# A change to a kernel

A Trainium2 kernel in Tile for eight cores. Each change is traced through the code before it is run; then its result is given, and at the end why.

## The inputs

From the reference program:

~~~python
D_MODEL = 1024
BATCH = 1
SEQ = 1024
DEPTH = 2
HEAD_DIM = 64
N_HEADS_A = 8
N_HEADS_B = 8
W_A = N_HEADS_A * HEAD_DIM
W_B = N_HEADS_B * HEAD_DIM
DILATED_PAIRS = ((128, 1), (512, 4), (2048, 16))
DSW_BLOCK = 64
GRID_W = 64
NA_ROWS = 8
NA_COLS = 16
NA_COL_BLOCK = 16
NA_COL_REGION = NA_COL_BLOCK + NA_COLS
N_HEADS_C = D_MODEL // (2 * HEAD_DIM)
DIFF_BLOCK = 128
D_FF = -(-8 * D_MODEL // (3 * 256)) * 256
RMS_EPS = 1e-6
SUBLN_EPS = 1e-5
kernel_name = "hybrid_dilated_natten_diffattn_encoder"
_drawn_inputs = setup_float32
def setup_float32(seed: int = 0) -> dict:
    key = jax.random.key(0)
    ks = jax.random.split(key, 24)
    f32 = jnp.float32
    def w(k, shape, fan_in):
        return jax.random.normal(k, shape, f32) * fan_in ** -0.5
    def gain(k, n):
        return 1.0 + 0.02 * jax.random.normal(k, (n,), f32)
    D = D_MODEL
    WC = N_HEADS_C * 2 * HEAD_DIM
    return {
        "x": jax.random.normal(ks[0], (BATCH, SEQ, D), f32),
        "a0_norm": gain(ks[1], D),
        "a0_w_in": w(ks[2], (D, 3 * W_A + 3 * W_B), D),
        "a0_w_out": w(ks[3], (W_A + W_B, D), W_A + W_B),
        "a0_rpb": 0.1 * jax.random.normal(ks[4], (N_HEADS_B, 2 * NA_ROWS - 1, 2 * NA_COLS - 1), f32),
        "f0_norm": gain(ks[5], D),
        "f0_w_gate": w(ks[6], (D, D_FF), D),
        "f0_w_up": w(ks[7], (D, D_FF), D),
        "f0_w_down": w(ks[8], (D_FF, D), D_FF),
        "a1_norm": gain(ks[9], D),
        "a1_w_qkv": w(ks[10], (D, 3 * WC), D),
        "a1_w_out": w(ks[11], (WC, D), WC),
        "a1_lam_q1": 0.1 * jax.random.normal(ks[12], (HEAD_DIM,), f32),
        "a1_lam_k1": 0.1 * jax.random.normal(ks[13], (HEAD_DIM,), f32),
        "a1_lam_q2": 0.1 * jax.random.normal(ks[14], (HEAD_DIM,), f32),
        "a1_lam_k2": 0.1 * jax.random.normal(ks[15], (HEAD_DIM,), f32),
        "a1_subln": gain(ks[16], 2 * HEAD_DIM),
        "f1_norm": gain(ks[17], D),
        "f1_w_gate": w(ks[18], (D, D_FF), D),
        "f1_w_up": w(ks[19], (D, D_FF), D),
        "f1_w_down": w(ks[20], (D_FF, D), D_FF),
        "final_norm": gain(ks[21], D),
    }
def setup_float32(seed=0):
    import zlib
    import numpy as np
    out = dict(_drawn_inputs(seed))
    spreads = {}
    factors = {'a0_norm': 5.161,
     'a0_rpb': 4.173,
     'f0_norm': 2.894,
     'a1_norm': 3.099,
     'a1_lam_q2': 200.0,
     'a1_subln': 26.054,
     'f1_norm': 14.59,
     'final_norm': 20.719}
    for name, (base, spread) in spreads.items():
        noise = np.random.default_rng([zlib.crc32(name.encode()), seed]).standard_normal(out[name].shape)
        drawn = base * np.exp(spread * noise) if base else spread * noise
        out[name] = __import__('jax').numpy.asarray(drawn.astype(out[name].dtype))
    for name, factor in factors.items():
        out[name] = (out[name] * factor).astype(out[name].dtype)
    return out
def setup_inputs():
    return {k: jnp.asarray(v).astype(jnp.bfloat16) for k, v in setup_float32(0).items()}
~~~

## The kernel

This version passes the check below.

~~~python
import math
from contextlib import ExitStack
import numpy as np
import concourse.bass as bass
from concourse import mybir
from concourse.kernels.custom_comms.mesh import tile_mesh_allgather_device, tile_mesh_alltoall_device
A = mybir.AluOpType
F = mybir.ActivationFunctionType
X = mybir.AxisListType.X
BF, F16, F32 = mybir.dt.bfloat16, mybir.dt.float16, mybir.dt.float32
GROUPS = [list(range(8))]
MESH = ("core_a", "core_b", "hbm")
NEG = -30000.0
WB = 12
OUTSTANDING = 3
LAM_INIT = 0.8 - 0.6 * math.exp(-0.3 * 1)
KT_RANGE = [(0, 3), (0, 3), (0, 4), (1, 5), (2, 6), (3, 7), (4, 7), (4, 7)]
def input_shard_spec():
    return {"a0_rpb": (MESH, None, None)}
def _strips():
    d = np.abs(np.arange(1920)[None, :] - 896 - np.arange(128)[:, None]).astype(np.float64)
    cnt = (d <= 64).astype(float) + ((d % 4 == 0) & (d <= 256)) + (d % 16 == 0)
    sa, sc = [], []
    for h in range(8):
        slope = 2.0 ** (-(h + 1))
        sa.append(np.where(cnt > 0, -slope * d + np.log(np.maximum(cnt, 1)), NEG))
        sc.append(-slope * d)
    return np.stack(sa).astype(np.float16), np.stack(sc).astype(np.float16)
def _masks():
    c = np.arange(64)
    wc = np.clip(c - 8, 0, 48)
    ok = (c[None, :] >= wc[:, None]) & (c[None, :] < wc[:, None] + 16)
    col = np.where(ok, 0.0, NEG)
    col = np.concatenate([col, col], 0)
    r2 = np.arange(128) // 64
    e = np.arange(5)[:, None, None] - 2
    dr = 2 * e + np.arange(2)[None, :, None] - r2[None, None, :]
    row = np.where((dr >= -4) & (dr <= 3), 0.0, NEG)
    row = np.broadcast_to(row.transpose(2, 0, 1)[:, :, :, None], (128, 5, 2, 64)).reshape(128, 640)
    return col.astype(np.float16), row.astype(np.float16)
def kernel(tc, ins, outs):
    nc = tc.nc
    sa_np, sc_np = _strips()
    col_np, row_np = _masks()
    c_sa = nc.inline_tensor(sa_np)
    c_sc = nc.inline_tensor(sc_np)
    c_col = nc.inline_tensor(col_np)
    c_row = nc.inline_tensor(row_np)
    c_id = nc.inline_tensor(np.eye(128, dtype=np.float16))
    consts = dict(sa=c_sa, sc=c_sc, col=c_col, row=c_row, id=c_id)
    ET = mybir.EngineType
    with ExitStack() as st:
        pools = (st.enter_context(tc.sbuf_pool(name="cst", bufs=1)), st.enter_context(tc.sbuf_pool(name="wp", bufs=1)),
                 st.enter_context(tc.sbuf_pool(name="act", bufs=1)), st.enter_context(tc.sbuf_pool(name="sc", bufs=2)),
                 st.enter_context(tc.psum_pool(name="ps", bufs=1)))
        with tc.manual_schedule(engines={ET.PE, ET.Activation, ET.DVE, ET.SP, ET.Pool}):
            _body(tc, ins, outs, consts, *pools)
def _body(tc, ins, outs, consts, cst, wp, ap, sp, ps):
    nc = tc.nc
    V, S, T, G = nc.vector, nc.scalar, nc.tensor, nc.gpsimd
    scratch = nc.dram_tensor("rpb_scratch", [64, 15 * 127], BF)
    pid = nc.sync.partition_id()
    def big(shape, dt, name):
        return ps.tile(shape, dt, name=name, tag="big", bufs=2)
    def small(shape, dt, name):
        return ps.tile(shape, dt, name=name, tag="small", bufs=4)
    stream = []
    gate = [None]
    def sync_dep(a, b):
        tc.add_manual_dep(a.ins, b.ins.name, mybir.DependencyInfo(mybir.DependencyClass.Sync, mybir.DependencyReason.DATA), reason="stream")
    def push(out, in_, chain=True):
        d = nc.sync.dma_start(out=out, in_=in_)
        if chain and len(stream) >= OUTSTANDING:
            sync_dep(d, stream[-OUTSTANDING])
        if gate[0] is not None:
            sync_dep(d, gate[0])
            gate[0] = None
        stream.append(d)
        return d
    def wtile(name, dt=BF, shape=(128, 8, 512)):
        return wp.tile(list(shape), dt, name=name, tag="w", bufs=WB)
    def load_cols(name, src, c0, n=512):
        t = wtile(name)
        for h in range(2):
            push(t[:, 4 * h:4 * h + 4, 0:n], src[h * 512:(h + 1) * 512, c0:c0 + n].rearrange("(k p) f -> p k f", p=128))
        return t
    def load_rows(name, src, r0, n=512):
        t = wtile(name)
        tv = t[:].rearrange("p (c h) f -> p c (h f)", c=4)
        for c in range(0, n // 128, 2):
            push(tv[:, c:c + 2, :], src[r0 + c * 128:r0 + (c + 2) * 128, :].rearrange("(c p) f -> p c f", p=128))
        return t
    ones = cst.tile([1, 1], F32, name="ones")
    G.memset(ones[:], 1.0)
    onesb = cst.tile([128, 1], BF, name="onesb")
    G.memset(onesb[:], 1.0)
    mhalf = cst.tile([128, 8], F32, name="mhalf")
    G.memset(mhalf[:], -0.5)
    warm = cst.tile([128, 512], BF, name="warm")
    V.memset(warm[:], 0.0)
    wps = small([128, 512], F32, "wps")
    def spin(t, n):
        for i in range(n):
            T.matmul(t[:, 0:512], lhsT=warm[:, 0:128], rhs=warm[:], start=True, stop=True)
    spin(wps, 6)
    idf = cst.tile([128, 128], F16, name="idf")
    S.dma_start(out=idf[:], in_=consts["id"][:, :])
    grow0 = cst.tile([8, 128], BF, name="grow0")
    S.dma_start(out=grow0[:], in_=ins["a0_norm"].rearrange("(k p) -> k p", p=128))
    act0 = cst.tile([1, 2], F32, name="act0")
    S.activation(act0[:, 0:1], ones[:], F.Exp)
    hT0 = [wtile(f"hT0{h}", F16, (128, 8, 8, 64)) for h in range(2)]
    class Gathers:
        def __init__(self, dsts):
            self.dsts, self.inc = dsts, {}
            self.cm = tc.collective(replica_groups=GROUPS, shared_outs=list(dsts), sems=len(dsts))
            self.cc = self.cm.__enter__()
        def send(self, i, src, pattern):
            with tc.spectator_scope("gather", notify=False):
                self.inc[i] = self.cc.remote_dma_broadcast_einops(self.dsts[i], src, remote_sem=self.cc.sems[i], repeat=pattern)
        def wait(self, i):
            with tc.spectator_scope("gather", notify=False):
                self.cc.wait_inc(self.cc.sems[i], self.inc[i], acquire=[self.dsts[i]])
        def close(self):
            self.cm.__exit__(None, None, None)
    ag0 = Gathers([t[:] for t in hT0])
    xown = ap.tile([128, 1024], BF, name="xown")
    for h in range(2):
        push(xown[h * 64:h * 64 + 64, :], ins["x"][0, bass.ds(pid * 64 + h * 512, 64), :], False)
    w0 = wtile("w0", BF, (128, 8, 6, 64))
    for j in (1, 0, 2):
        for hf in range(2):
            push(w0[:, :, 2 * j + hf, :],
                 ins["a0_w_in"][:, bass.ds(pid * 64 + (3 * hf + j) * 512, 64)].rearrange("(k p) f -> p k f", p=128), False)
    rp = sp.tile([64, 15, 127], BF, name="rp", tag="bB1")
    G.memset(rp[:], 0.0)
    rsrc = ins["a0_rpb"]
    G.dma_start(out=rp[:, :, 48:79], in_=bass.AP(rsrc[0].tensor, rsrc[0].offset, [[0, 64], [31, 15], [1, 31]]))
    push(scratch[:, :], rp[:].rearrange("p a b -> p (a b)"), False)
    def late_loads(after):
        gate[0] = after
        push(colm[:], consts["col"][:, :], False)
        push(rowm[:], consts["row"][:, :], False)
        for r2 in range(2):
            push(graw[r2 * 64:(r2 + 1) * 64], bass.AP(sten, 63 + (1 - r2) * 127, [[L - 1, 64], [127, 14], [1, 64]]), False)
        push(stripA[:], consts["sa"][bass.ds(pid, 1), :, :].rearrange("o p f -> (o p) f"), False)
        for i, n in enumerate(gnames):
            push(grow[8 * i:8 * i + 8, :], ins[n].rearrange("(k p) -> k p", p=128), False)
        push(grow[24:25, :], ins["a1_subln"][:].unsqueeze(0), False)
        for i, n in enumerate(("a1_lam_q1", "a1_lam_k1", "a1_lam_q2", "a1_lam_k2")):
            push(lamv[:, i, :], ins[n][:].unsqueeze(0).to_broadcast([128, 64]), False)
    stripA = cst.tile([128, 1920], F16, name="stripA")
    grow = cst.tile([25, 128], BF, name="grow")
    gnames = ("f0_norm", "a1_norm", "f1_norm")
    colm = cst.tile([128, 64], F16, name="colm")
    rowm = cst.tile([128, 640], F16, name="rowm")
    graw = cst.tile([128, 14, 64], BF, name="graw")
    L = 15 * 127
    sten = scratch[:, :].tensor
    lamv = cst.tile([128, 4, 64], BF, name="lamv")
    idb = cst.tile([128, 128], BF, name="idb")
    V.tensor_copy(idb[:], idf[:])
    id32 = cst.tile([128, 128], F32, name="id32")
    V.tensor_copy(id32[:], idf[:])
    pg0 = small([128, 8], BF, "pg0")
    T.transpose(pg0[:], grow0[:], idb[0:8, 0:8])
    gall = cst.tile([128, 33], F32, name="gall")
    gains = {n: gall[:, 8 * i:8 * i + 8] for i, n in enumerate(("a0_norm",) + gnames)}
    subl = cst.tile([128, 1], F32, name="subl")
    def rstd_of(ss, n, eps, tag, width=1):
        ms = sp.tile([128, width], F32, name=f"ms_{tag}")
        G.tensor_scalar(ms[:], ss, 1.0 / n, eps, A.mult, A.add)
        r = sp.tile([128, width], F32, name=f"rstd_{tag}")
        G.tensor_tensor(r[:], ms[:], mhalf[:, 0:width], A.pow)
        return r
    def a2a(src, shape, name, dt=F16):
        dst = ap.tile(shape, dt, name=name, tag=name[:-1])
        tile_mesh_alltoall_device(tc, dst[:], src[:], replica_groups=GROUPS)
        return dst
    x = ap.tile([128, 2, 8, 64], F32, name="x")
    class OutProj:
        def __init__(self, RY, wo, tag):
            self.RY, self.wo, self.first = RY, wo, None
            self.yp = small([128, 8, 64], F32, f"yp{tag}")
        def mm(self, m0, m1):
            for m in range(m0, m1):
                for r in range(8):
                    q = T.matmul(self.yp[:, m, :], lhsT=self.wo[m // 4][:, r, (m % 4) * 128:(m % 4) * 128 + 128], rhs=self.RY[:, r, :],
                                 start=(r == 0), stop=(r == 7))
                    self.first = self.first or q
    def add_half(yp, h, scale=1.0):
        V.scalar_tensor_tensor(x[:, h], yp, scale, x[:, h], A.mult, A.add)
    def make_hT(hT, h, pre):
        V.tensor_tensor(hT[:, :, h * 64:h * 64 + 64], x[:, h], gains[f"{pre}_norm"].unsqueeze(2).to_broadcast([128, 8, 64]), A.mult)
    def rstd_sq(src):
        sq = sp.tile([128, 8, 64], BF, name="sq")
        S.activation(sq[:], src, F.Square)
        return sq
    def rstd_half(src, tag, dup=1, psf=small):
        return rstd_ss(rstd_sq(src), tag, dup, psf)
    def rstd_ss(sq, tag, dup=1, psf=small):
        n = 64 * dup
        pr = psf([128, 8], F32, f"ssp{tag}")
        for k in range(8):
            for d in range(dup):
                T.matmul(pr[d * 64:d * 64 + 64, 0:1], lhsT=sq[:, k, :], rhs=onesb[:], start=(k == 0), stop=(k == 7))
        ms = sp.tile([128, 1], F32, name="msh")
        V.tensor_scalar(ms[0:n], pr[0:n, 0:1], 1.0 / 1024, 1e-6, A.mult, A.add)
        rs = sp.tile([128, 1], F32, name="rsh", bufs=4)
        G.tensor_tensor(rs[0:n], ms[0:n], mhalf[0:n, 0:1], A.pow)
        return rs
    def row_half(rs, rows, h, tag, scales, psf=small):
        pr = psf([128, 64], F32, f"rowp{tag}")
        T.matmul(pr[:], lhsT=rs[0:64, 0:1].to_broadcast([64, 128]), rhs=id32[0:64, 0:64], start=True, stop=True)
        for row, sc in zip(rows, scales):
            S.activation(row[:, h * 64:h * 64 + 64], pr[:], F.Copy, scale=sc)
    class Ffn:
        SIZES = [512] * 5 + [256]
        def __init__(self, pre, tag, pdt, pscale):
            self.pre, self.tag, self.pdt, self.pscale = pre, tag, pdt, pscale
            self.w = {}
            self.todo = [(k, j) for j in range(6) for k in "gud"]
            self.hT = ap.tile([128, 8, 128], F16, name=f"hTf{tag}", tag="hT", bufs=2)
            self.row = sp.tile([128, 128], F32, name=f"row{tag}", tag="row")
            self.rowu = self.row if pscale == 1.0 else sp.tile([128, 128], F32, name=f"rowu{tag}", tag="rowu", bufs=1)
            self.pr, self.ps, self.pend, self.yp, self.started = {}, {}, [], None, set()
        def load(self, n):
            for k, j in self.todo[:n]:
                sz, nm = self.SIZES[j], f"{self.pre}{k}{j}"
                if k == "d":
                    self.w[k, j] = load_rows(nm, ins[f"{self.pre}_w_down"], j * 512, sz)
                else:
                    self.w[k, j] = load_cols(nm, ins[f"{self.pre}_w_{'gate' if k == 'g' else 'up'}"], j * 512, sz)
            self.todo = self.todo[n:]
        def prep(self, h):
            make_hT(self.hT, h, self.pre)
        def rows(self, h, rs, psf=small):
            if self.pscale == 1.0:
                row_half(rs, [self.row], h, f"f{self.tag}{h}", [1.0], psf)
            else:
                row_half(rs, [self.row, self.rowu], h, f"f{self.tag}{h}", [1.0, 1.0 / self.pscale], psf)
        def geom(self, h):
            return (128, slice(0, 128)) if h is None else (64, slice(h * 64, h * 64 + 64))
        def mm(self, j, h=None):
            m = self.SIZES[j] // 128
            nt, ts = self.geom(h)
            self.ps[j, h] = []
            for k in "gu":
                p = small([128, 4, nt], F32, f"{k}{self.tag}{j}{h}")
                for c in range(m):
                    for kc in range(8):
                        T.matmul(p[:, c, :], lhsT=self.w[k, j][:, kc, c * 128:(c + 1) * 128], rhs=self.hT[:, kc, ts], start=(kc == 0), stop=(kc == 7))
                self.ps[j, h].append(p)
        def ev(self, j, h=None):
            m = self.SIZES[j] // 128
            nt, ts = self.geom(h)
            g, u = self.ps[j, h]
            t1 = sp.tile([128, 4, nt], F32, name="t1")
            V.tensor_tensor(t1[:, 0:m, :], g[:, 0:m, :], self.row[:, ts].unsqueeze(1).to_broadcast([128, m, nt]), A.mult)
            sg = sp.tile([128, 4, nt], F32, name="sg")
            S.activation(sg[:, 0:m, :], t1[:, 0:m, :], F.Silu)
            V.tensor_tensor(sg[:, 0:m, :], sg[:, 0:m, :], self.rowu[:, ts].unsqueeze(1).to_broadcast([128, m, nt]), A.mult)
            pr = sp.tile([128, 4, nt], self.pdt, name=f"pr{self.tag}", tag="pr", bufs=5)
            V.tensor_tensor(pr[:, 0:m, :], u[:, 0:m, :], sg[:, 0:m, :], A.mult)
            self.pr[j, h] = pr
            self.pend.append((j, h))
        def flush(self, n=1):
            for j, h in self.pend[:n]:
                self.down(j, h)
            self.pend = self.pend[n:]
        def unit(self, j, h=None):
            old = len(self.pend)
            self.mm(j, h)
            self.ev(j, h)
            if old:
                self.flush()
        def down(self, j, h=None):
            if self.yp is None:
                self.yp = big([128, 8, 128], F32, f"fy{self.tag}")
            m = self.SIZES[j] // 128
            ts = slice(0, 128) if h is None else slice(h * 64, h * 64 + 64)
            wdj = self.w["d", j][:].rearrange("p (c h) f -> p c (h f)", c=4)
            for c in range(m):
                for o in range(8):
                    st_ = o // 4 not in self.started
                    self.started.add(o // 4)
                    T.matmul(self.yp[:, o, ts], lhsT=wdj[:, c, o * 128:(o + 1) * 128], rhs=self.pr[j, h][:, c, :],
                             start=st_, stop=(j == 5 and c == m - 1), skip_group_check=True)
        def out(self, h):
            return self.yp[:, :, h * 64:h * 64 + 64]
    def second_half(f, op, pre):
        add_half(op.yp[:], 1)
        f.prep(1)
        f.mm(pre, 0)
        rs = rstd_half(x[:, 1], f"f{f.tag}1", psf=big)
        f.ev(pre, 0)
        f.mm(0, 1)
        f.rows(1, rs, big)
        f.ev(0, 1)
        f.load(18)
        f.flush()
        for j in range(1, pre + 1):
            f.unit(j, 1)
            f.flush()
    def enter_ffn(f, op, RY, wo):
        add_half(op.yp[:], 0)
        f.prep(0)
        sq = rstd_sq(x[:, 0])
        S.activation(act0[:, 0:1], ones[:], F.Silu)
        f.mm(0, 0)
        rs = rstd_ss(sq, f"f{f.tag}0", psf=big)
        op1 = OutProj(RY, wo, f"a{f.tag}1")
        op1.mm(0, 3)
        gate[0] = op1.first
        f.rows(0, rs, big)
        op1.mm(3, 8)
        f.ev(0, 0)
        second_half(f, op1, 1)
    QK0 = ap.tile([128, 2, 1024], F16, name="QK0", tag="RQ")
    xt = small([128, 8, 128], BF, "xt")
    for k in range(8):
        T.transpose(xt[:, k, :], xown[:, k * 128:(k + 1) * 128], idb[:])
    ss0 = sp.tile([128, 2], F32, name="ss0")
    junk = sp.tile([128, 1024], BF, name="sqjunk", tag="pA")
    S.activation(junk[:, 0:512], xown[:, 0:512], F.Square, accum_out=ss0[:, 0:1])
    V.tensor_tensor_reduce(junk[:, 512:1024], xown[:, 512:1024], xown[:, 512:1024], 1.0, 0.0, A.mult, A.add, ss0[:, 1:2])
    ms0 = sp.tile([128, 1], F32, name="ms0")
    V.tensor_scalar(ms0[:], ss0[:, 1:2], 1.0 / 1024, 1e-6, A.mult, A.add)
    V.scalar_tensor_tensor(ms0[:], ss0[:, 0:1], 1.0 / 1024, ms0[:], A.mult, A.add)
    V.tensor_copy(gall[:, 0:8], pg0[:])
    rs0 = sp.tile([128, 1], F32, name="rs0")
    G.tensor_tensor(rs0[:], ms0[:], mhalf[:, 0:1], A.pow)
    rowp0 = small([128, 128], F32, "rowp0")
    T.matmul(rowp0[:], lhsT=rs0[:, 0:1].to_broadcast([128, 128]), rhs=id32[:], start=True, stop=True)
    hg0 = [sp.tile([128, 8, 64], F32, name="hg") for h in range(2)]
    for h in range(2):
        V.tensor_tensor(hg0[h][:], xt[:, :, h * 64:h * 64 + 64], gains["a0_norm"].unsqueeze(2).to_broadcast([128, 8, 64]), A.mult)
    for h in range(2):
        hn = ap.tile([128, 8, 64], F16, name=f"hn0{h}", tag=f"hn{h}")
        q = V.tensor_tensor(hn[:], hg0[h][:], rowp0[:, h * 64:h * 64 + 64].unsqueeze(1).to_broadcast([128, 8, 64]), A.mult)
        ag0.send(h, hn[:], "R p k t -> S p k R t")
    late_loads(q)
    for h in range(2):
        ag0.wait(h)
    ag0.close()
    hT0 = [t[:].rearrange("p k r t -> p k (r t)") for t in hT0]
    for h in range(2):
        S.copy(x[:, h], xt[:, :, h * 64:h * 64 + 64])
    spin(wps, 13)
    def proj0(h, j):
        acc = small([128, 512], F32, f"qk0{h}{j}")
        for kc in range(8):
            q = T.matmul(acc[:], lhsT=w0[:, kc, 2 * j:2 * j + 2, :].rearrange("p a d -> p (a d)"), rhs=hT0[h][:, kc, :],
                         start=(kc == 0), stop=(kc == 7))
            if h == 1 and j == 1 and kc == 0:
                gate[0] = q
        if j:
            V.tensor_copy(QK0[:, j, h * 512:h * 512 + 256], acc[:, 0:256])
            S.copy(QK0[:, j, h * 512 + 256:h * 512 + 512], acc[:, 256:512])
        else:
            S.activation(QK0[:, j, h * 512:(h + 1) * 512], acc[:], F.Copy, scale=0.125)
    proj0(0, 1)
    proj0(0, 0)
    pg = small([128, 25], BF, "pg")
    T.transpose(pg[:], grow[:], idb[0:25, 0:25])
    gB = cst.tile([128, 896], F16, name="gB")
    V.tensor_tensor(gB[:].rearrange("p (j k) -> p j k", k=64), graw[:], colm[:].unsqueeze(1).to_broadcast([128, 14, 64]), A.add)
    gM = cst.tile([128, 640], F16, name="gM")
    V.tensor_tensor(gM[:], gB[:, 128:768], rowm[:], A.add)
    proj0(1, 1)
    V.tensor_copy(gall[:, 8:33], pg[:])
    V.tensor_scalar(subl[:], gall[:, 32:33], 1.0 - LAM_INIT, None, A.mult)
    wo0 = []
    for i in range(2):
        t = wtile(f"wo0{i}")
        for hf in range(2):
            push(t[hf * 64:hf * 64 + 64],
                 ins["a0_w_out"][hf * 512:(hf + 1) * 512, i * 512:(i + 1) * 512].rearrange("(r p) n -> p r n", p=64))
        wo0.append(t)
    f0 = Ffn("f0", 0, F16, 16.0)
    f0.load(10)
    V0 = ap.tile([128, 8, 128], F16, name="V0", tag="RV")
    YT = [ap.tile([128, 8, 64], F16, name=f"YT0{h}", tag=f"YT{h}") for h in range(2)]
    sAs, sBs, st2s, bAs, bBs, pAs, pBs, ys0 = ({} for _ in range(8))
    def s0A(b):
        sAs[b] = sA = big([128, 1024], F32, f"sA{b}")
        st2s[b] = sp.tile([128, 4], F32, name="st2", bufs=4)
        for half in range(2):
            T.matmul(sA[:, half * 512:(half + 1) * 512], lhsT=QK0[0:64, 0, b * 128:(b + 1) * 128],
                     rhs=QK0[0:64, 1, half * 512:(half + 1) * 512], start=True, stop=True)
    def s0B(b):
        lo, hi = KT_RANGE[b]
        sBs[b] = sB = big([128, 1024], F32, f"sB{b}")
        for half in range(2):
            k0 = lo + half * 4
            k1 = min(hi + 1, k0 + 4)
            if k1 > k0:
                T.matmul(sB[:, half * 512:half * 512 + (k1 - k0) * 128], lhsT=QK0[64:128, 0, b * 128:(b + 1) * 128],
                         rhs=QK0[64:128, 1, k0 * 128:k1 * 128], start=True, stop=True)
    def nkb(b):
        return KT_RANGE[b][1] - KT_RANGE[b][0] + 1
    def ttrA(b):
        bAs[b] = sp.tile([128, 1024], F32, name="bA")
        V.tensor_tensor_reduce(bAs[b][:], sAs[b][:], stripA[:, (7 - b) * 128:(7 - b) * 128 + 1024], -1.0, 3e38, A.add, A.min, st2s[b][:, 0:1])
    def ttrB(b):
        nk = nkb(b) * 128
        if 2 <= b <= 5:
            biasB = gM[:]
        else:
            e0 = KT_RANGE[b][0] - b + 3
            biasB = gB[:, e0 * 128:e0 * 128 + nk]
        bBs[b] = sp.tile([128, 1024], F32, name="bB", tag="bB1")
        V.tensor_tensor_reduce(bBs[b][:, 0:nk], sBs[b][:, 0:nk], biasB, -1.0, 3e38, A.add, A.min, st2s[b][:, 1:2])
    def expA(b):
        pAs[b] = sp.tile([128, 1024], F16, name="pA")
        S.activation(pAs[b][:], bAs[b][:], F.Exp, scale=-1.0, bias=st2s[b][:, 0:1], accum_out=st2s[b][:, 2:3])
    def expB(b):
        nk = nkb(b) * 128
        pBs[b] = sp.tile([128, 1024], F16, name="pB", tag="pB1")
        S.activation(pBs[b][:, 0:nk], bBs[b][:, 0:nk], F.Exp, scale=-1.0, bias=st2s[b][:, 1:2], accum_out=st2s[b][:, 3:4])
    s0A(0)
    s0B(0)
    ttrA(0)
    expA(0)
    ttrB(0)
    vps = []
    for h in range(2):
        vp = small([128, 4, 128], F32, f"vp0{h}")
        vps.append(vp)
        for t in range(4):
            for kc in range(8):
                T.matmul(vp[:, t, :], lhsT=hT0[h][:, kc, t * 128:t * 128 + 128],
                         rhs=w0[:, kc, 4:6, :].rearrange("p a d -> p (a d)"), start=(kc == 0), stop=(kc == 7))
        if h == 0:
            s0A(1)
    s0B(1)
    V.tensor_copy(V0[:, 0:4, :], vps[0][:])
    RY0, os0 = {}, {}
    def fin0(b):
        rl = sp.tile([128, 2], F32, name="rl", bufs=3)
        V.reciprocal(rl[:], st2s[b][:, 2:4])
        ys0[b] = y = sp.tile([128, 128], F16, name="y")
        V.tensor_tensor(y[:].rearrange("p (h d) -> p h d", h=2), os0[b][:].rearrange("p (h d) -> p h d", h=2),
                        rl[:].unsqueeze(2).to_broadcast([128, 2, 64]), A.mult)
    for b in range(8):
        lo, nb = KT_RANGE[b][0], nkb(b)
        expB(b)
        if b == 0:
            S.copy(V0[:, 4:8, :], vps[1][:])
        if b < 7:
            ttrA(b + 1)
            expA(b + 1)
        if b > 0:
            fin0(b - 1)
        ptA = small([128, 8, 128], F16, f"ptA{b}")
        for k in range(8):
            T.transpose(ptA[:, k, :], pAs[b][:, k * 128:(k + 1) * 128], idf[:])
        pT = sp.tile([128, 13, 128], F16, name="pT")
        V.tensor_copy(pT[:, 0:8, :], ptA[:])
        if b == 7:
            op = OutProj(RY0[0], wo0, "a00")
            op.mm(0, 3)
        ptB = small([128, 1024], F16, f"ptB{b}")
        for k in range(nb):
            T.transpose(ptB[:, k * 128:(k + 1) * 128], pBs[b][:, k * 128:(k + 1) * 128], idf[:])
        if b > 0:
            T.transpose(ptB[:, 640:768], ys0[b - 1][:], idf[:])
        S.copy(pT[:, 8:8 + nb, :], ptB[:, 0:nb * 128].rearrange("p (k q) -> p k q", q=128))
        if b > 0:
            c = (b - 1) % 4
            S.copy(YT[(b - 1) // 4][:, 2 * c:2 * c + 2, :], ptB[:, 640:768].rearrange("p (r t) -> p r t", r=2))
            if c == 3:
                RY0[0] = a2a(YT[0], [128, 8, 64], "RY00")
        if b < 7:
            ttrB(b + 1)
        if b < 6:
            s0A(b + 2)
        if b == 1:
            proj0(1, 0)
        if b == 7:
            op.mm(3, 6)
        os0[b] = o = small([128, 128], F32, f"o0{b}")
        for k in range(8):
            T.matmul(o[:, 0:64], lhsT=pT[:, k, :], rhs=V0[:, k, 0:64], start=(k == 0), stop=(k == 7))
        for k in range(nb):
            T.matmul(o[:, 64:128], lhsT=pT[:, 8 + k, :], rhs=V0[:, lo + k, 64:128], start=(k == 0), stop=(k == nb - 1))
        if b < 6:
            s0B(b + 2)
    op.mm(6, 8)
    fin0(7)
    yt = small([128, 128], F16, "yt7")
    T.transpose(yt[:], ys0[7][:], idf[:])
    S.copy(YT[1][:, 6:8, :], yt[:].rearrange("p (r t) -> p r t", r=2))
    RY0[1] = a2a(YT[1], [128, 8, 64], "RY10")
    enter_ffn(f0, op, RY0[1], wo0)
    w1 = wtile("w1", BF, (128, 8, 3, 128))
    for i in range(3):
        push(w1[:, :, i, :], ins["a1_w_qkv"][:, bass.ds(pid * 128 + i * 1024, 128)].rearrange("(k p) f -> p k f", p=128))
    stripC = cst.tile([128, 1920], F16, name="stripC")
    push(stripC[:], consts["sc"][bass.ds(pid, 1), :, :].rearrange("o p f -> (o p) f"))
    gfin = cst.tile([128, 512], BF, name="gfin")
    for h in range(2):
        push(gfin[h * 64:h * 64 + 64, :], ins["final_norm"][h * 512:(h + 1) * 512].unsqueeze(0).to_broadcast([64, 512]))
    wo1 = [load_cols(f"wo1{i}", ins["a1_w_out"], i * 512) for i in range(2)]
    f1 = Ffn("f1", 1, BF, 1.0)
    QK1 = ap.tile([128, 2, 1024], F16, name="QK1", tag="RQ")
    RV = ap.tile([128, 8, 128], F16, name="RV1", tag="RV")
    hA = [wtile(f"hA{h}", F16, (128, 8, 8, 64)) for h in range(2)]
    def norm_gather(h, psf):
        add_half(f0.out(h), h, 16.0)
        hg = sp.tile([128, 8, 64], F32, name="hg")
        V.tensor_tensor(hg[:], x[:, h], gains["a1_norm"].unsqueeze(2).to_broadcast([128, 8, 64]), A.mult)
        sq = rstd_sq(x[:, h])
        yield
        rs = rstd_ss(sq, f"a1{h}", psf=psf)
        yield
        row = sp.tile([128, 64], F32, name="row1")
        row_half(rs, [row], 0, f"a1{h}", [1.0], psf)
        hn = ap.tile([128, 8, 64], F16, name=f"hn{h}", tag=f"hn{h}")
        V.tensor_tensor(hn[:], hg[:], row[:].unsqueeze(1).to_broadcast([128, 8, 64]), A.mult)
        ag1.send(h, hn[:], "R p k t -> S p k R t")
        ag1.wait(h)
        yield
    def qk1(h, j):
        al = hA[h][:].rearrange("p k r t -> p k (r t)")
        acc = small([128, 512], F32, f"qk1{h}{j}")
        for kc in range(8):
            q = T.matmul(acc[:], lhsT=w1[:, kc, j, :], rhs=al[:, kc, :], start=(kc == 0), stop=(kc == 7))
            if h == 1 and j == 1 and kc == 0:
                gate[0] = q
            if kc % 2:
                yield
        c0 = h * 512
        if j:
            V.tensor_copy(QK1[:, j, c0:c0 + 256], acc[:, 0:256])
            S.copy(QK1[:, j, c0 + 256:c0 + 512], acc[:, 256:512])
        else:
            S.activation(QK1[:, j, c0:c0 + 512], acc[:], F.Copy, scale=0.125)
    def step(gen, n=9):
        for _ in range(n):
            if next(gen, 1):
                return
    def v1(h):
        al = hA[h][:].rearrange("p k r t -> p k (r t)")
        vp = small([128, 4, 128], F32, f"vp1{h}")
        for t in range(4):
            for kc in range(8):
                T.matmul(vp[:, t, :], lhsT=al[:, kc, t * 128:(t + 1) * 128], rhs=w1[:, kc, 2, :], start=(kc == 0), stop=(kc == 7))
        if h:
            V.tensor_copy(RV[:, 4 * h:4 * h + 4, :], vp[:])
        else:
            S.copy(RV[:, 4 * h:4 * h + 4, :], vp[:])
    for u in ((2, 0), (3, 0), (4, 0), (5, 0), (2, 1)):
        f0.unit(*u)
    lsum = cst.tile([128, 2], F32, name="lsum")
    ljunk = cst.tile([128, 64], F32, name="ljunk")
    for i in range(2):
        V.tensor_tensor_reduce(ljunk[:], lamv[:, 2 * i, :], lamv[:, 2 * i + 1, :], 1.0, 0.0, A.mult, A.add, lsum[:, i:i + 1])
    ag1 = Gathers([t[:] for t in hA])
    n0 = norm_gather(0, big)
    next(n0)
    f0.mm(3, 1)
    next(n0)
    f0.ev(3, 1)
    f0.flush()
    next(n0)
    f0.unit(4, 1)
    f0.unit(5, 1)
    f0.flush()
    lexp = cst.tile([128, 2], F32, name="lexp")
    S.activation(lexp[:], lsum[:], F.Exp)
    n1 = norm_gather(1, big)
    next(n1)
    k0, q0 = qk1(0, 1), qk1(0, 0)
    step(k0, 3)
    next(n1)
    step(k0)
    step(q0, 2)
    next(n1)
    step(q0)
    ag1.close()
    nlam = cst.tile([128, 1], F32, name="nlam")
    V.scalar_tensor_tensor(nlam[:], lexp[:, 1:2], -LAM_INIT, lexp[:, 0:1], A.add, A.subtract)
    idl = cst.tile([128, 128], F32, name="idl")
    V.tensor_scalar(idl[:], idf[:], nlam[:], None, A.mult)
    v1(0)
    spin(big([128, 512], F32, "spin1"), 4)
    step(qk1(1, 1))
    f1.load(9)
    YT1 = [ap.tile([128, 8, 64], F16, name=f"YT1{h}", tag=f"YT{h}") for h in range(2)]
    ss1, st1, bb1, pp1, os1, y1, aTs, nl0 = ({} for _ in range(8))
    def s1(*todo):
        for b, i in todo:
            if i == 0:
                ss1[b], bb1[b], pp1[b] = {}, {}, {}
                st1[b] = sp.tile([128, 4], F32, name="st2", bufs=4)
            ss1[b][i] = big([128, 1024], F32, f"s1{b}{i}")
        for b, i in todo:
            for half in range(2):
                T.matmul(ss1[b][i][:, half * 512:(half + 1) * 512], lhsT=QK1[i * 64:i * 64 + 64, 0, b * 128:(b + 1) * 128],
                         rhs=QK1[i * 64:i * 64 + 64, 1, half * 512:(half + 1) * 512], start=True, stop=True)
    def ttr1(b, i):
        bb1[b][i] = sp.tile([128, 1024], F32, name=f"b1{i}", tag=("bA", "bB1")[i])
        V.tensor_tensor_reduce(bb1[b][i][:], ss1[b][i][:],
                               stripC[:, (7 - b) * 128:(7 - b) * 128 + 1024], -1.0, 3e38, A.add, A.min, st1[b][:, i:i + 1])
    def exp1(b, i):
        pp1[b][i] = sp.tile([128, 1024], F16, name=f"p1{i}", tag=("pA", "pB1")[i])
        S.activation(pp1[b][i][:], bb1[b][i][:], F.Exp, scale=-1.0, bias=st1[b][:, i:i + 1], accum_out=st1[b][:, 2 + i:3 + i])
    def part1(b):
        ats = [small([128, 4, 128], F32, f"at{b}{h}") for h in range(2)]
        for h in range(2):
            for k in range(4):
                kk = h * 4 + k
                T.matmul(ats[h][:, k, :], lhsT=pp1[b][0][:, kk * 128:(kk + 1) * 128], rhs=idf[:], start=(k == 0), stop=False, skip_group_check=True)
        return ats
    def part2(b, ats, D):
        for h in (1, 0):
            for k in range(4):
                kk = h * 4 + k
                T.matmul(ats[h][:, k, :], lhsT=pp1[b][1][:, kk * 128:(kk + 1) * 128], rhs=D[:], start=False, stop=(k == 3), skip_group_check=True)
        aTs[b] = aT = sp.tile([128, 8, 128], BF, name="aT", tag="pT")
        V.tensor_copy(aT[:, 4:8, :], ats[1][:])
        S.copy(aT[:, 0:4, :], ats[0][:])
    def pv1(b):
        ot = small([128, 256], F32, f"o1{b}")
        for k in range(8):
            T.matmul(ot[:, 0:128], lhsT=aTs[b][:, k, :], rhs=RV[:, k, :], start=(k == 0), stop=(k == 7))
        os1[b] = ot
        yj = sp.tile([128, 128], F32, name="yj")
        yss[b] = sp.tile([128, 1], F32, name="yss")
        S.activation(yj[:], ot[:, 0:128], F.Square, accum_out=yss[b][:])
    def norm1(b, E):
        ms = sp.tile([128, 1], F32, name="yms")
        E.tensor_scalar(ms[:], yss[b][:], 1.0 / 128, nl0[b][:], A.mult, A.add)
        yr[b] = sp.tile([128, 1], F32, name="yr", bufs=3)
        G.tensor_tensor(yr[b][:], ms[:], mhalf[:, 0:1], A.pow)
    def y1s(b):
        y1[b] = sp.tile([128, 128], F16, name="y1", bufs=4)
        V.tensor_scalar(y1[b][:], os1[b][:, 0:128], yr[b][:], None, A.mult)
    def ytr(b, t):
        v = t.bitcast(F16)
        for i in range(2):
            T.transpose(v[:, i * 128:(i + 1) * 128], y1[b + i][:], idf[:])
        c, h = b % 4, b // 4
        S.activation(YT1[h][:, 2 * c:2 * c + 4, :], v.rearrange("p (r t) -> p r t", r=4), F.Copy, scale=subl[:])
    yss, yr = {}, {}
    s1((0, 0))
    ttr1(0, 0)
    exp1(0, 0)
    s1((0, 1))
    ttr1(0, 1)
    exp1(0, 1)
    s1((1, 0))
    RY1 = {}
    for b in range(8):
        ats = part1(b)
        if b < 7:
            ttr1(b + 1, 0)
            exp1(b + 1, 0)
        D = sp.tile([128, 128], BF, name="D")
        rl = sp.tile([128, 1], F32, name="rl1", bufs=3)
        V.reciprocal(rl[:], st1[b][:, 3:4])
        G.tensor_scalar(D[:], idl[:], st1[b][:, 2:3], rl[:], A.mult, A.mult)
        nl0[b] = sp.tile([128, 1], F32, name="nl0", bufs=3)
        G.tensor_scalar(nl0[b][:], st1[b][:, 2:3], st1[b][:, 2:3], 1e-5, A.mult, A.mult)
        if b > 1:
            y1s(b - 2)
        if b < 7:
            s1((b + 1, 1))
        if b > 0:
            pv1(b - 1)
        if b < 6:
            s1((b + 2, 0))
        if b == 0:
            step(qk1(1, 0))
            v1(1)
        if b == 7:
            op = OutProj(RY1[0], wo1, "a10")
            op.mm(0, 4)
        if b < 7:
            ttr1(b + 1, 1)
        part2(b, ats, D)
        if b < 7:
            exp1(b + 1, 1)
        if b > 2 and b % 2:
            ytr(b - 3, os1[b - 1][:, 128:256])
            if b == 5:
                RY1[0] = a2a(YT1[0], [128, 8, 64], "RY01")
        if b > 0:
            norm1(b - 1, G)
    op.mm(4, 6)
    pv1(7)
    op.mm(6, 8)
    y1s(6)
    norm1(7, V)
    y1s(7)
    ytr(6, os1[7][:, 128:256])
    RY1[1] = a2a(YT1[1], [128, 8, 64], "RY11")
    enter_ffn(f1, op, RY1[1], wo1)
    ov = outs[0][0].rearrange("(h r t) (g f) -> h g t r f", h=2, r=8, g=2)
    def final(h, fill, fill2):
        xb = sp.tile([128, 8, 64], BF, name="xb")
        V.tensor_tensor(xb[:], f1.out(h), x[:, h], A.add)
        fill()
        rs = rstd_half(xb[:], f"fin{h}", 2, big)
        pt = small([128, 4, 128], BF, f"fin{h}")
        for k in range(8):
            T.transpose(pt[(k // 4) * 64:(k // 4) * 64 + 64, k % 4, :], xb[:, k, :], idb[:])
        fill2()
        of = sp.tile([128, 2, 256], BF, name="of")
        every = wtile(f"every{h}")
        ev = every[:].rearrange("p (q a) f -> p q (a f)", q=2).rearrange("p q (r f) -> p q r f", r=8)
        ag = Gathers([ev[:, q] for q in range(2)])
        for q in range(2):
            V.scalar_tensor_tensor(of[:, q, :], pt[:].rearrange("p c f -> p (c f)")[:, q * 256:(q + 1) * 256], rs[:], gfin[:, q * 256:(q + 1) * 256], A.mult, A.mult)
            ag.send(q, of[:, q, :], "R p f -> S p R f")
        for q in range(2):
            ag.wait(q)
        ag.close()
        for q in range(2):
            for g in range(2):
                nc.sync.dma_start(out=ov[h, g][:, :, q * 256:(q + 1) * 256], in_=ev[g * 64:g * 64 + 64, q])
    def fill():
        f1.ev(3, 1)
        f1.flush()
    for u in ((2, 0), (3, 0), (4, 0), (5, 0), (2, 1)):
        f1.unit(*u)
    final(0, lambda: f1.mm(3, 1), fill)
    f1.unit(4, 1)
    f1.unit(5, 1)
    f1.flush()
    final(1, lambda: None, lambda: None)
~~~

## The check

Each version is built for the chip and then run in the instruction-level simulator with its race detector on. The run must end, and the outputs must be finite and agree with the reference within bounds. A version can fail by a data race, a semaphore race, a deadlock, NaN or inf, wrong values, a read of memory that it has not written, or a refusal by the build. The simulator fills memory that was never written with NaN and refuses most reads of bytes that still belong to an earlier tile. Tile gives a tile its slot at its first write; tiles of one tag take their slots in the order in which the code first writes them, while other ready work may be reordered; a deadlock over slots is found when the kernel is built.

## Change 1, to the kernel above

~~~diff
--- before.py
+++ after.py
@@ -303,7 +303,6 @@
             f.unit(j, 1)
             f.flush()
     def enter_ffn(f, op, RY, wo):
-        add_half(op.yp[:], 0)
         f.prep(0)
         sq = rstd_sq(x[:, 0])
         S.activation(act0[:, 0:1], ones[:], F.Silu)
@@ -347,27 +346,42 @@
     for h in range(2):
         S.copy(x[:, h], xt[:, :, h * 64:h * 64 + 64])
     spin(wps, 13)
+    def projk(h, w, src, dst, tag):
+        for c in range(2):
+            acc = small([128, 256], F32, f"pk{tag}{h}{c}")
+            for kc in range(8):
+                q = T.matmul(acc[:], lhsT=w(kc), rhs=src[:, kc, c * 256:(c + 1) * 256], start=(kc == 0), stop=(kc == 7))
+                if h == 1 and c == 0 and kc == 0:
+                    gate[0] = q
+                if kc % 4 == 3:
+                    yield
+            o = dst[:, h * 512 + c * 256:h * 512 + c * 256 + 256]
+            if c:
+                S.copy(o, acc[:])
+            else:
+                V.tensor_copy(o, acc[:])
+    def projq(h, w, src, dst, tag):
+        acc = small([128, 512], F32, f"pq{tag}{h}")
+        for kc in range(8):
+            T.matmul(acc[:], lhsT=w(kc), rhs=src[:, kc, :], start=(kc == 0), stop=(kc == 7))
+            if kc % 2:
+                yield
+        S.activation(dst[:, h * 512:(h + 1) * 512], acc[:], F.Copy, scale=0.125)
+    def step(gen, n=9):
+        for _ in range(n):
+            if next(gen, 1):
+                return
     def proj0(h, j):
-        acc = small([128, 512], F32, f"qk0{h}{j}")
-        for kc in range(8):
-            q = T.matmul(acc[:], lhsT=w0[:, kc, 2 * j:2 * j + 2, :].rearrange("p a d -> p (a d)"), rhs=hT0[h][:, kc, :],
-                         start=(kc == 0), stop=(kc == 7))
-            if h == 1 and j == 1 and kc == 0:
-                gate[0] = q
-        if j:
-            V.tensor_copy(QK0[:, j, h * 512:h * 512 + 256], acc[:, 0:256])
-            S.copy(QK0[:, j, h * 512 + 256:h * 512 + 512], acc[:, 256:512])
-        else:
-            S.activation(QK0[:, j, h * 512:(h + 1) * 512], acc[:], F.Copy, scale=0.125)
-    proj0(0, 1)
-    proj0(0, 0)
+        return (projk if j else projq)(h, lambda kc: w0[:, kc, 2 * j:2 * j + 2, :].rearrange("p a d -> p (a d)"), hT0[h], QK0[:, j, :], "0")
+    step(proj0(0, 1))
+    step(proj0(0, 0))
     pg = small([128, 25], BF, "pg")
     T.transpose(pg[:], grow[:], idb[0:25, 0:25])
     gB = cst.tile([128, 896], F16, name="gB")
     V.tensor_tensor(gB[:].rearrange("p (j k) -> p j k", k=64), graw[:], colm[:].unsqueeze(1).to_broadcast([128, 14, 64]), A.add)
     gM = cst.tile([128, 640], F16, name="gM")
     V.tensor_tensor(gM[:], gB[:, 128:768], rowm[:], A.add)
-    proj0(1, 1)
+    step(proj0(1, 1))
     V.tensor_copy(gall[:, 8:33], pg[:])
     V.tensor_scalar(subl[:], gall[:, 32:33], 1.0 - LAM_INIT, None, A.mult)
     wo0 = []
@@ -435,18 +449,21 @@
             s0A(1)
     s0B(1)
     V.tensor_copy(V0[:, 0:4, :], vps[0][:])
-    RY0, os0 = {}, {}
+    RY0, os0, rls0 = {}, {}, {}
+    def rec0(b):
+        rls0[b] = sp.tile([128, 2], F32, name="rl", bufs=3)
+        V.reciprocal(rls0[b][:], st2s[b][:, 2:4])
     def fin0(b):
-        rl = sp.tile([128, 2], F32, name="rl", bufs=3)
-        V.reciprocal(rl[:], st2s[b][:, 2:4])
         ys0[b] = y = sp.tile([128, 128], F16, name="y")
         V.tensor_tensor(y[:].rearrange("p (h d) -> p h d", h=2), os0[b][:].rearrange("p (h d) -> p h d", h=2),
-                        rl[:].unsqueeze(2).to_broadcast([128, 2, 64]), A.mult)
+                        rls0[b][:].unsqueeze(2).to_broadcast([128, 2, 64]), A.mult)
     for b in range(8):
         lo, nb = KT_RANGE[b][0], nkb(b)
         expB(b)
         if b == 0:
             S.copy(V0[:, 4:8, :], vps[1][:])
+        if b > 0:
+            rec0(b - 1)
         if b < 7:
             ttrA(b + 1)
             expA(b + 1)
@@ -458,8 +475,7 @@
         pT = sp.tile([128, 13, 128], F16, name="pT")
         V.tensor_copy(pT[:, 0:8, :], ptA[:])
         if b == 7:
-            op = OutProj(RY0[0], wo0, "a00")
-            op.mm(0, 3)
+            op.mm(2, 6)
         ptB = small([128, 1024], F16, f"ptB{b}")
         for k in range(nb):
             T.transpose(ptB[:, k * 128:(k + 1) * 128], pBs[b][:, k * 128:(k + 1) * 128], idf[:])
@@ -476,9 +492,11 @@
         if b < 6:
             s0A(b + 2)
         if b == 1:
-            proj0(1, 0)
+            step(proj0(1, 0))
         if b == 7:
-            op.mm(3, 6)
+            op.mm(6, 8)
+            rec0(7)
+            add_half(op.yp[:], 0)
         os0[b] = o = small([128, 128], F32, f"o0{b}")
         for k in range(8):
             T.matmul(o[:, 0:64], lhsT=pT[:, k, :], rhs=V0[:, k, 0:64], start=(k == 0), stop=(k == 7))
@@ -486,7 +504,9 @@
             T.matmul(o[:, 64:128], lhsT=pT[:, 8 + k, :], rhs=V0[:, lo + k, 64:128], start=(k == 0), stop=(k == nb - 1))
         if b < 6:
             s0B(b + 2)
-    op.mm(6, 8)
+        if b == 6:
+            op = OutProj(RY0[0], wo0, "a00")
+            op.mm(0, 2)
     fin0(7)
     yt = small([128, 128], F16, "yt7")
     T.transpose(yt[:], ys0[7][:], idf[:])
@@ -522,34 +542,16 @@
         ag1.wait(h)
         yield
     def qk1(h, j):
-        al = hA[h][:].rearrange("p k r t -> p k (r t)")
-        acc = small([128, 512], F32, f"qk1{h}{j}")
-        for kc in range(8):
-            q = T.matmul(acc[:], lhsT=w1[:, kc, j, :], rhs=al[:, kc, :], start=(kc == 0), stop=(kc == 7))
-            if h == 1 and j == 1 and kc == 0:
-                gate[0] = q
-            if kc % 2:
-                yield
-        c0 = h * 512
-        if j:
-            V.tensor_copy(QK1[:, j, c0:c0 + 256], acc[:, 0:256])
-            S.copy(QK1[:, j, c0 + 256:c0 + 512], acc[:, 256:512])
-        else:
-            S.activation(QK1[:, j, c0:c0 + 512], acc[:], F.Copy, scale=0.125)
-    def step(gen, n=9):
-        for _ in range(n):
-            if next(gen, 1):
-                return
+        return (projk if j else projq)(h, lambda kc: w1[:, kc, j, :], hA[h][:].rearrange("p k r t -> p k (r t)"), QK1[:, j, :], "1")
     def v1(h):
         al = hA[h][:].rearrange("p k r t -> p k (r t)")
         vp = small([128, 4, 128], F32, f"vp1{h}")
         for t in range(4):
             for kc in range(8):
                 T.matmul(vp[:, t, :], lhsT=al[:, kc, t * 128:(t + 1) * 128], rhs=w1[:, kc, 2, :], start=(kc == 0), stop=(kc == 7))
-        if h:
-            V.tensor_copy(RV[:, 4 * h:4 * h + 4, :], vp[:])
-        else:
-            S.copy(RV[:, 4 * h:4 * h + 4, :], vp[:])
+            if t < 3:
+                yield
+        S.copy(RV[:, 4 * h:4 * h + 4, :], vp[:])
     for u in ((2, 0), (3, 0), (4, 0), (5, 0), (2, 1)):
         f0.unit(*u)
     lsum = cst.tile([128, 2], F32, name="lsum")
@@ -583,7 +585,7 @@
     V.scalar_tensor_tensor(nlam[:], lexp[:, 1:2], -LAM_INIT, lexp[:, 0:1], A.add, A.subtract)
     idl = cst.tile([128, 128], F32, name="idl")
     V.tensor_scalar(idl[:], idf[:], nlam[:], None, A.mult)
-    v1(0)
+    step(v1(0))
     spin(big([128, 512], F32, "spin1"), 4)
     step(qk1(1, 1))
     f1.load(9)
@@ -650,10 +652,16 @@
     s1((0, 1))
     ttr1(0, 1)
     exp1(0, 1)
+    va, qa = v1(1), qk1(1, 0)
+    step(va, 2)
     s1((1, 0))
+    step(va)
     RY1 = {}
     for b in range(8):
         ats = part1(b)
+        if b == 7:
+            op = OutProj(RY1[0], wo1, "a10")
+            op.mm(0, 4)
         if b < 7:
             ttr1(b + 1, 0)
             exp1(b + 1, 0)
@@ -669,17 +677,15 @@
             s1((b + 1, 1))
         if b > 0:
             pv1(b - 1)
-        if b < 6:
-            s1((b + 2, 0))
         if b == 0:
-            step(qk1(1, 0))
-            v1(1)
-        if b == 7:
-            op = OutProj(RY1[0], wo1, "a10")
-            op.mm(0, 4)
+            step(qa, 2)
+        if b == 1:
+            step(qa)
         if b < 7:
             ttr1(b + 1, 1)
         part2(b, ats, D)
+        if b < 6:
+            s1((b + 2, 0))
         if b < 7:
             exp1(b + 1, 1)
         if b > 2 and b % 2:
@@ -691,8 +697,10 @@
     op.mm(4, 6)
     pv1(7)
     op.mm(6, 8)
+    spin(big([128, 512], F32, "spin2"), 4)
     y1s(6)
     norm1(7, V)
+    add_half(op.yp[:], 0)
     y1s(7)
     ytr(6, os1[7][:, 128:256])
     RY1[1] = a2a(YT1[1], [128, 8, 64], "RY11")
~~~

### Trace

1. Hunks in order.
 - `enter_ffn` loses `add_half(op.yp[:], 0)`.
 - `projk`, `projq` and `step` are defined early; `proj0` returns a generator. K now uses two `small` tiles [128,256], Q one.
 - `fin0` splits its reciprocal into `rec0` (tag `rl`, 3 slots).
 - Output projection a00 moves: `mm(0,2)` at b=6, `mm(2,6)` and `mm(6,8)` at b=7, then `rec0(7)` and `add_half`.
 - `qk1` delegates to the shared generators; `v1` becomes a generator that always evacuates on ScalarE.
 - `v1(1)` runs before the second loop, and `qk1(1,0)` is spread over b=0 and b=1.
 - `s1((b+2,0))` moves after `part2`; a10's `mm(0,4)` moves after `part1(7)`.
 - `spin2` (tag `big`) and `add_half` are added after the loop.

2. Do the generators run to the end? `projk` yields at kc 3 and 7 for c=0,1, so 4 yields and a fifth call that ends it. `projq` has 4 yields plus the end, `v1` 3 plus the end. `step` makes up to 9 calls, and `next(gen, 1)` returns 1 only at exhaustion. `step(k0, 3)` goes through c=0, its VectorE copy and half of c=1; `step(k0)` completes it with the ScalarE copy. `step(va, 2)` then `step(va)` does t=0,1 and t=2,3 plus the copy. `step(qa, 2)` then `step(qa)` does kc 0-3, then 4-7 and the activation. No generator is left unfinished.

3. Are the indices and operands right? For h=1, c=1 the destination is columns 768:1024 and the source 256:512 of `hT0[1]`, which was already flattened to `p k (r t)`. The h=0 and c=0 blocks fill the remaining columns exactly once. Each accumulator is at most 512 fp32, one bank, and has its own start over kc. The PSUM reads are by VectorE and ScalarE, with F16 output in SBUF. Each lambda's `j` belongs to its own call. The gate is set at h=1, c=0, kc=0 of `projk` only, so the pushes for `wo0` and `f1.load` still have their matmul.

4. Early `small` slots, four banks. First writes run wps s0, pg0 s1, xt s2, rowp0 s3, pk00 s0, pk01 s1, pq00 s2, pg s3, pk10 s0, pk11 s1, vp00 s2, vp01 s3. Does pg block vp01? It is released by `V.tensor_copy(gall[:, 8:33], pg[:])`, written before. xt is released by the two `S.copy(x[:, h], ...)`, before the projections. VectorE holds pk10's copy behind the `gB` add, which waits for `graw` and `colm`; those DMAs hang on the earlier `late_loads(q)`, not on pk10. No cycle.

5. Is the reciprocal fed? `rec0(b-1)` reads `st2s[b-1][:, 2:4]`: column 2 comes from `expA(b-1)` and column 3 from `expB(b-1)`, both issued on ScalarE in earlier code. At b=1 that is block 0; at b=7 block 6. `rec0(7)` follows `expB(7)`, at the top of b=7. `fin0(7)` then reads `rls0[7]`. At most two `rl` tiles are live against three slots.

6. Does a00 start too soon? `RY0[0]` is assigned when b-1=3, at b=4, and `op` is created at the end of b=6. The exchange needs only YT0, written on ScalarE at b=4, so TensorE waiting on it at b=6 closes no loop between cores. Rows m=0..7 are covered by 0-2, 2-6 and 6-8.

7. The yp tile now spans other work. Live tiles at b=7: o06, yp, ptA7 until `fin0(6)` frees o06; then yp, ptA7, ptB7, and o07 after the copies. Never above four. Does interleaving damage its sums? The Trainium skill's PSUM page says a first matmul clears the written bits of its own bank; each m group finishes its eight r before the next starts, and the intervening transposes lie in other banks. `add_half` follows `op.mm(6, 8)`, so VectorE waits on completed sums. yt7 can then reuse yp's slot: its release precedes `fin0(7)` on VectorE, and needs only TensorE work written earlier.

8. Is the residual added exactly once? Removing the line in `enter_ffn` affects both callers. For f0 the addition sits at b=7; for f1 after `norm1(7, V)`. Both precede `f.prep(0)`, which reads `x[:, 0]`, and follow the earlier writers (`S.copy` and `norm_gather`). Half 1 remains in `second_half`. The sums hold.

9. Second loop, readers of moved work. `pv1(0)` at b=1 reads all of RV; `v1(1)` is completed before the loop. Q columns 512 onward are first needed by `s1((4,0))`, at b=2; `step(qa)` is at b=1. K half 1 is finished by `step(qk1(1, 1))`. hA[1] has been awaited in n1's third part.

10. Second-loop `small` slots. At b=0: ats0 s0,s1, pq11 s2. b=1: ats1 s3,s0, o10 s1; the four live tiles are pq11, two ats and o10, and pq11 ends right after. b=2: ats2 s2,s3, o11 s0; pq11's activation precedes. b=3: ats3 s1,s2, with o10 read last by `y1s(0)` at b=2. b=7: ats7 s1,s2, yp s3, o16 s0. While yp is first written, o15 is still live, which makes exactly four; `y1s(5)` is then issued before `pv1(6)` and needs only `norm1(5, G)` from b=6. `pv1(7)` takes s1 after `part2(7)`. No wait points forward.

11. `big` order remains (0,0), (0,1), (1,0), (1,1), (2,0), (2,1). With two slots, (2,0) needs `ttr1(1,0)`, written at b=0 earlier. `ttr1(b+2,0)` in the next iteration follows its scores. `spin2` comes after the last ttr1 has drained both slots; its tile is written only and is released when its matmuls end, so later `big` tiles can take it.

12. Weight slots: `f1.load(9)` needs nine of twelve while w1, two wo1 and hA stay live, so a load waits for hA or w1. Their last readers now end at b=1. Does TensorE depend on those loads before that? f1 weights are first read in `enter_ffn`, after the loop, and `qk1` and `v1` need only w1 and hA. The SP queue merely waits longer.

13. Forecast. No fault was met. The riskiest new access is yp for a10, placed as the fourth live `small` tile at b=7; it closes on `y1s(5)`, which releases o15 ahead of `pv1(6)`. The version should pass, with a small remainder for slot behaviour of the builder.

Verdict before the run: it passes the check (chance of passing: 88 in 100).

### Result

The version passed the check.

## Why change 1 passed

A near version read memory that it had not written, or went out of bounds:

~~~text
concourse.bass_interp.WorkerFailure: Worker process crashed during simulation: 1 (exit code 1), 2 (exit code 1), 3 (exit code 1), 4 (exit code 1), 5 (exit code 1), 6 (exit code 1), 7 (exit code 1), 8 (exit code 1)
Worker 1 raised RuntimeError: Attempt to read data for sbuf tensor QK1_1446 (id: 157) accessed memory that's potentially conflicting with
- QK0_173 (line 318, id: 29)
(The other workers' errors are in this exception's `raised`, and on stderr.)
~~~

From that version to this one:

~~~diff
--- before.py
+++ after.py
@@ -450,11 +450,12 @@
     s0B(1)
     V.tensor_copy(V0[:, 0:4, :], vps[0][:])
-    RY0, os0 = {}, {}
+    RY0, os0, rls0 = {}, {}, {}
+    def rec0(b):
+        rls0[b] = sp.tile([128, 2], F32, name="rl", bufs=3)
+        V.reciprocal(rls0[b][:], st2s[b][:, 2:4])
     def fin0(b):
-        rl = sp.tile([128, 2], F32, name="rl", bufs=3)
-        V.reciprocal(rl[:], st2s[b][:, 2:4])
         ys0[b] = y = sp.tile([128, 128], F16, name="y")
         V.tensor_tensor(y[:].rearrange("p (h d) -> p h d", h=2), os0[b][:].rearrange("p (h d) -> p h d", h=2),
-                        rl[:].unsqueeze(2).to_broadcast([128, 2, 64]), A.mult)
+                        rls0[b][:].unsqueeze(2).to_broadcast([128, 2, 64]), A.mult)
     for b in range(8):
         lo, nb = KT_RANGE[b][0], nkb(b)
@@ -462,4 +463,6 @@
         if b == 0:
             S.copy(V0[:, 4:8, :], vps[1][:])
+        if b > 0:
+            rec0(b - 1)
         if b < 7:
             ttrA(b + 1)
@@ -473,6 +476,5 @@
         V.tensor_copy(pT[:, 0:8, :], ptA[:])
         if b == 7:
-            op = OutProj(RY0[0], wo0, "a00")
-            op.mm(0, 3)
+            op.mm(2, 6)
         ptB = small([128, 1024], F16, f"ptB{b}")
         for k in range(nb):
@@ -493,5 +495,7 @@
             step(proj0(1, 0))
         if b == 7:
-            op.mm(3, 6)
+            op.mm(6, 8)
+            rec0(7)
+            add_half(op.yp[:], 0)
         os0[b] = o = small([128, 128], F32, f"o0{b}")
         for k in range(8):
@@ -501,7 +505,8 @@
         if b < 6:
             s0B(b + 2)
-    op.mm(6, 8)
+        if b == 6:
+            op = OutProj(RY0[0], wo0, "a00")
+            op.mm(0, 2)
     fin0(7)
-    add_half(op.yp[:], 0)
     yt = small([128, 128], F16, "yt7")
     T.transpose(yt[:], ys0[7][:], idf[:])
@@ -673,6 +678,8 @@
         if b > 0:
             pv1(b - 1)
-        if b < 2:
+        if b == 0:
             step(qa, 2)
+        if b == 1:
+            step(qa)
         if b < 7:
             ttr1(b + 1, 1)
~~~

The change cuts the Q projection of token half 1 into pieces. `projq` yields after kc 1, 3, 5 and 7, and its evacuation `S.activation(dst[:, h * 512:(h + 1) * 512], ...)` stands after the last yield, so it runs only on a fifth `next`. Here `if b == 0: step(qa, 2)` makes calls one and two, and `if b == 1: step(qa)` makes calls three to five. `QK1[:, 0, 512:1024]` is therefore written at b=1, before `s1((b + 2, 0))` at b=2 reads it for block 4.

The near version had `if b < 2: step(qa, 2)`: four calls in all. The matmuls ran, but the generator stopped at its last yield and the activation was never emitted.

`QK1` shares tag `"RQ"` with `QK0` in a pool with `bufs=1`, so those bytes still belonged to the earlier tile. The message says so: a read of `QK1_1446` conflicting with `QK0_173`. The reader is likely the score matmul of `s1((4, 0))`; the message does not name it.

The rule comes from the code and the message: code after a generator's last yield needs one call more than there are yields. On a chip, not run, those matmuls would read QK0's old values and give wrong attention.

The trace in hindsight. The forecast was right. Step 2 decided it: it counted "4 yields plus the end" for `projq` and saw that `step(qa, 2)` then `step(qa)` reaches the activation; step 9 placed the first reader at b=2. The trace did not name the shared `"RQ"` slot that a missing call would expose.

Step 12 is false in part: "Their last readers now end at b=1", said of hA and w1. For `hA[0]` the last reader is `step(v1(0))`, written before `f1.load(9)`; only `hA[1]` and `w1` are read until b=1.

The slot numbers in steps 4 and 10 rest on a guess at slot choice. The pass settles that no slot deadlock was found when the kernel was built, and that the moved residual adds agree with the reference.

To carry over. When a block is turned into a generator and stepped in parts, count the yields and add one: code after the last yield, such as the copy out of PSUM, runs only if the calls exceed the yields. Then check that this call comes before the first reader of its destination.
